# A change to a kernel

A Trainium2 kernel in raw Bass. Each change is traced through the code before it is run; then its result is given, and at the end why.

## The inputs

From the reference program:

~~~python
D_MODEL = 1024
BATCH = 1
SEQ = 512
DEPTH = 2
HEAD_DIM = 64
N_HEADS_TOTAL = D_MODEL // HEAD_DIM
N_HEADS_A = N_HEADS_TOTAL // 4
N_HEADS_B = N_HEADS_TOTAL // 4
N_HEADS_C = N_HEADS_TOTAL // 2
N_KV_C = N_HEADS_C // 4
N_IDX_HEADS = 4
IDX_DIM = HEAD_DIM
TOPK_MAX = 256
WINDOW = 128
BLOCK = 128
ROPE_THETA = 10000.0
NORM_EPS = 1e-6
MIX_WIDTH = N_HEADS_TOTAL * HEAD_DIM
D_FF = -(-8 * D_MODEL // (3 * 256)) * 256
_COLS = (N_HEADS_A * HEAD_DIM, HEAD_DIM, HEAD_DIM,
         N_IDX_HEADS * IDX_DIM, IDX_DIM, N_IDX_HEADS,
         N_HEADS_B * HEAD_DIM, N_HEADS_B * HEAD_DIM, N_HEADS_B * HEAD_DIM,
         N_HEADS_C * HEAD_DIM, N_KV_C * HEAD_DIM, N_KV_C * HEAD_DIM)
IN_COLS = sum(_COLS)
CHUNK = 64
Q_BLOCK = 128
RMS_EPS = 1e-6
SUBLN_EPS = 1e-5
D_MIX = D_MODEL
D_FF_2 = 4 * D_MODEL
DA_WIDTH = D_MIX // 4
DA_V = 64
DA_HEADS = DA_WIDTH // DA_V
DA_QK = DA_V // 2
MLA_WIDTH = D_MIX // 4
MLA_V = 64
MLA_HEADS = MLA_WIDTH // MLA_V
MLA_NOPE = 64
def setup_inputs(seed=0):
    out = dict(first_inputs(seed))
    for name, value in second_inputs(seed + 1).items():
        if name != "x":
            out[name + "_2"] = value
    return out
def setup_inputs(seed=0):
    import zlib
    import numpy as np
    out = dict(_drawn_inputs(seed))
    spreads = {}
    factors = {'ln1': 3.907,
     'ln2': 6.288,
     'qn_a': 8.0,
     'kn_a': 8.0,
     'qn_c': 8.0,
     'kn_c': 8.0,
     'sinks': 22.199,
     'g_out': 5.52,
     'norm_g_2': 16.191,
     'diff_lambda_2': 8.0,
     'diff_subln_g_2': 200.0,
     'mla_q_norm_g_2': 64.0,
     'mla_kv_norm_g_2': 60.127,
     'conv_b_2': 60.176,
     'ssm_norm_g_2': 64.0,
     'b_ada_2': 3.57,
     'a_log_2': 2.69,
     'd_skip_2': 64.0}
    for name, (base, spread) in spreads.items():
        noise = np.random.default_rng([zlib.crc32(name.encode()), seed]).standard_normal(out[name].shape)
        drawn = base * np.exp(spread * noise) if base else spread * noise
        out[name] = jnp.asarray(drawn.astype(out[name].dtype))
    for name, factor in factors.items():
        out[name] = (out[name] * factor).astype(out[name].dtype)
    return out
~~~

## The kernel

This version passes the check below. Parts that the changes do not touch are left out, as marked.

~~~python
import math
from contextlib import ExitStack
import numpy as np
import concourse.bass as bass
from concourse import mybir
F32 = mybir.dt.float32
I32 = mybir.dt.int32
ALU = mybir.AluOpType
ACT = mybir.ActivationFunctionType
AX = mybir.AxisListType
P = 128
SEQ = 512
D = 1024
DEPTH = 2
KT = D // P
QT = SEQ // P
HD = 64
FF1 = 2816
FT1 = FF1 // P
FF2 = 4096
FT2 = FF2 // P
SLAB = 4096
SLOT = SLAB
RING = 2
NEG = -1.0e30
TAKEN = -3.0e38
TOPK = 128
PIECE = 256
PIECES = 6 * D // PIECE
LAYERS = 2 * DEPTH
EPS = 1e-6
TWO_PI = 2.0 * math.pi
ROUND = 1.5 * 2.0 ** 23
PI_A = 6.28125
PI_B = math.floor((TWO_PI - PI_A) * 2.0 ** 22) / 2.0 ** 22
PI_C = TWO_PI - PI_A - PI_B
PI_MAX = 3.1415925
SUB_EPS = 1e-5
MOD_SLABS = 6 * D // 512
MOD_FIRST = 4
MOD_EARLY = 2
HALF1 = (tuple(range(0, 6)), tuple(range(6, 11)))
HALF2 = (tuple(range(0, 8)), tuple(range(8, 16)))
NQ = D // 256
HALF = SEQ // 2
SIDES = (slice(0, HALF), slice(HALF, SEQ))
ORDER = ((0, 1, 2, 3, 4, 5, 6, 7), (0, 4, 1, 5, 2, 6, 3, 7))
C_IDENT, C_ONES, C_BD64, C_ROT64, C_TRI, C_STRICT, C_STRICTNEG, C_CAUSALNEG = (P * i for i in range(8))
C_BAND = 8 * P
C_FOLD = 10 * P
C_COS = 11 * P
C_SIN = C_COS + SEQ
C_SELH = C_SIN + SEQ
C_ROTM = C_SELH
C_DELTA = C_SELH + 8 * P
C_CHUNK = C_DELTA + SEQ
C_MISC = C_CHUNK + SEQ
C_N = C_MISC + 16
def constants():
    c = np.zeros((P, C_N), np.float32)
    i = np.arange(P)
    c[:, C_IDENT:C_IDENT + P] = np.eye(P)
    c[:, C_ONES:C_ONES + P] = 1
    c[:, C_BD64:C_BD64 + P] = (i[:, None] // 64) == (i[None, :] // 64)
    c[:, C_TRI:C_TRI + P] = i[:, None] >= i[None, :]
    c[:, C_STRICT:C_STRICT + P] = i[:, None] < i[None, :]
    c[:, C_STRICTNEG:C_STRICTNEG + P] = np.where(i[:, None] < i[None, :], 0, NEG)
    c[:, C_CAUSALNEG:C_CAUSALNEG + P] = np.where(i[None, :] <= i[:, None], 0, NEG)
    c[:, C_BAND:C_BAND + P] = np.where(i[None, :] > i[:, None], 0, NEG)
    c[:, C_BAND + P:C_BAND + 2 * P] = np.where(i[None, :] <= i[:, None], 0, NEG)
    for m in range(16):
        c[64 + m + 16, C_ROTM + 64 + m] = -1
        c[64 + m, C_ROTM + 64 + m + 16] = 1
    c[:, C_DELTA:C_DELTA + P] = np.eye(P)
    c[:, C_CHUNK + SEQ - P:C_CHUNK + SEQ] = np.where(i[None, :] // 64 <= i[:, None] // 64, 0, NEG)
    inv = (1.0 / (np.float32(10000.0) ** (np.arange(0, HD, 2, dtype=np.float32) / np.float32(HD)))).astype(np.float32)
    ang = np.arange(SEQ, dtype=np.float32)[None, :] * inv[i % 64 // 2][:, None]
    c[:, C_COS:C_COS + SEQ] = np.cos(ang)
    c[:, C_SIN:C_SIN + SEQ] = np.where(i[:, None] % 2 == 0, -np.sin(ang), np.sin(ang))
    for h in range(8):
        c[h, C_SELH + h * P:C_SELH + (h + 1) * P] = 1
    c[:, C_FOLD:C_FOLD + P] = (i[:, None] % 32) == (i[None, :] % 32)
    m = c[:, C_MISC:]
    m[:, 8:12] = (i[:, None] // 32) == np.arange(4)[None, :]
    m[:, 0] = EPS
    m[:, 1] = SUB_EPS
    m[:, 5] = -0.5 * EPS
    m[:, 12] = np.where(i < HD, 1.0 / 16, 1.0)
    for l in range(DEPTH):
        m[:, 2 + l] = 0.8 - 0.6 * np.exp(-0.3 * l)
    inv2 = (1.0 / (np.float32(10000.0) ** (np.arange(0, 32, 2, dtype=np.float32) / np.float32(32)))).astype(np.float32)
    m[64:96, 4] = inv2[np.arange(32) % 16]
    return c
class Signal:
    def __init__(self, sem, per, base=0):
        self.sem, self.per, self.base, self.seen = sem, per, base, 0
    def up(self):
        self.seen += 1
        return self.sem, 1
    def now(self):
        return self.sem, self.base + self.seen
    def after(self, l, k):
        return self.sem, l * self.per + (self.base + k)
    def check(self, times):
        assert self.seen == times * self.per, (self.sem, self.seen, self.per)
class Chain:
    def __init__(self, sem):
        self.sem, self.n = sem, 0
    def up(self):
        self.n += 1
        return self.sem, 1
    def last(self):
        return self.sem, self.n
class Banks:
    def __init__(self, full, free, base):
        self.full, self.free, self.uses = full, free, list(base)
        self.where, self.turn = {}, {}
    def add(self, job, group):
        t = self.turn.get(group, 0)
        self.turn[group] = t + 1
        b = group[t % len(group)]
        self.where[job] = (b, self.uses[b])
        self.uses[b] += 1
    def bank(self, l, job):
        return self.where[(l,) + job][0]
    def has(self, l, job):
        return (l,) + job in self.where
    def before(self, l, job):
        b, n = self.where[(l,) + job]
        return self.free[b], n
    def ready(self, l, job):
        b, n = self.where[(l,) + job]
        return self.full[b], n + 1
    def taken(self, l, job):
        b, n = self.where[(l,) + job]
        return self.free[b], n + 1
MAIN = (0, 1, 2, 3)
SIDE = (4, 5, 6, 7)
PROJ, ROWS, TURN, OUT, SMALL = (0, 1), (2, 3), (4, 5), (6,), (7,)
QI, KI, KA, QA, QB, KB, KC, QC = 0, 2, 3, 4, 6, 8, 10, 12
TILES1 = (0, 1, 2, 10, 12, 13, 14, 15, 4, 5, 6, 7, 8, 9)
NT1 = len(TILES1)
ROPED = [n for n in TILES1 if n not in (6, 7, 8, 9)]
NORMED = [n for n in ROPED if n > 1]
SHARED = (KI, KC)
TURNED_BEHIND = {("v", 0): ROPED[:2], ("kq", 0): ROPED[2:3], ("qa", 0): ROPED[3:6], ("qb", 0): ROPED[6:]}
PAIRED = [i // 2 + HD // 2 * (i % 2) for i in range(HD)]
SLAB_OF_TILE = {n: (("qi", "kq", "qa", "qb")[k // 4], k % 4) for k, n in enumerate(TILES1)}
V_A, V_WI, V_B, V_C, V_N = 0, 64, 68, 324, 452
GROUPS1 = [("c", 4 * kv, 4, i) for kv in range(2) for i in range(QT)]
GROUPS1 += [("a", 0, 4, 0), ("a", 0, 4, 1), ("a", 0, 2, 2), ("a", 2, 2, 2), ("a", 0, 2, 3), ("a", 2, 2, 3)]
NC1 = 2 * QT
def keys_of(group):
    kind, h, nh, i = group
    return list(range(max(i - 1, 0), i + 1)) if kind == "c" else list(range(i + 1))
def chunks_of(group):
    n = group[2] * len(keys_of(group))
    return [(0, min(n, 4))] + ([(4, n)] if n > 4 else [])
def woven(*streams):
    out = []
    for start, end, chunks in streams:
        for n, chunk_ in enumerate(chunks):
            out.append((start + (end - start) * (n + 0.5) / len(chunks), chunk_))
    return [st for _, chunk_ in sorted(out, key=lambda x: x[0]) for st in chunk_]
def group_slots(groups):
    out = []
    for j in range(len(groups) + 3):
        early, late = [], []
        if 0 <= j - 3 < len(groups):
            early.append(("on", groups[j - 3]))
        if j < len(groups):
            early.append(("sc", groups[j]))
        if 0 <= j - 2 < len(groups):
            late.append(("pv", groups[j - 2]))
        if 0 <= j - 1 < len(groups):
            late.append(("tp", groups[j - 1]))
        if 0 <= j - 3 < len(groups):
            late.append(("ot", groups[j - 3]))
        out += [early, late]
    return out
def stick_slots():
    out = []
    for s in range(4 + 4):
        slot = []
        if 0 <= s - 3 < 4:
            slot.append(("bon", s - 3))
        if 0 <= s - 2 < 4:
            slot.append(("bpv", s - 2))
        if s < 4:
            slot += [("bz", s, 0), ("bz", s, 1), ("bl", s)]
        if 0 <= s - 1 < 4:
            slot += [("br", s - 1, 0), ("br", s - 1, 1), ("be", s - 1)]
        if s < 4:
            slot.append(("bs", s))
        if s - 3 in (1, 3):
            slot.append(("bot", (s - 3) // 2))
        out += [[st] for st in slot]
    return out
def ffn_units(halves, wide):
    out = []
    for hf, pairs in enumerate(halves):
        out += [("gu", p, j) for p in pairs for j in range(wide)]
        out += [("dn", hf, m, c) for m in range(NQ) for c in range(2)]
    return out
FFN1, FFN2 = ffn_units(HALF1, 2), ffn_units(HALF2, 1)
def chunk(halves, u):
    if u[0] == "gu":
        return 0, KT // 2
    n = len(halves[u[1]])
    return (0, (n + 1) // 2) if u[3] == 0 else ((n + 1) // 2, n // 2)
def opens(u):
    return u[0] == "gu" or u[3] == 0
def closes(u):
    return u[0] == "gu" or u[3] == 1
def product(u, j):
    return ("p",) + u[:3] + (j,)
SETS1 = [u[:3] for u in FFN1 if closes(u)]
SETS2 = [u[:3] for u in FFN2 if closes(u)]
OPEN1 = [u for u in FFN1 if not closes(u)]
OPEN2 = [u for u in FFN2 if not closes(u)]
def slab_of(blk, u):
    if u[0] == "gu":
        return "gu", u[1] if blk == 1 else u[1] // 2
    return "dn", (u[1], u[2])
def ffn_slabs(blk):
    out = []
    for u in FFN1 if blk == 1 else FFN2:
        if slab_of(blk, u) not in out:
            out.append(slab_of(blk, u))
    return out
PIECE_AT1, PIECE_AT2 = tuple(range(1, 12)) + tuple(range(20, 33)), tuple(range(1, 25))
def ffn_steps(units, wide, when, after):
    o, turn, at = [], 0, None
    for t, u in enumerate(units):
        if when and t == when[-1] + 2:
            o.append(("mb", at))
        o.append(("unit",) + u)
        turn += closes(u)
        if t + 2 < len(units):
            o.append(("S",) + units[t + 2])
        if t in when:
            p = when.index(t)
            o += [("ma", 2 * p), ("ma", 2 * p + 1), ("mt", p)]
        if when and t == when[-1] + 1:
            at = 4 * ((turn + 1) % 2)
            o.append(("mm", at))
        if u[0] == "gu" and u[2] == wide - 1:
            o.append(("turn", u[1]))
        o += after(t)
    return o
def order1(l):
    if l == 0:
        o = [("nq",), ("mg", 0), ("ns", 0)]
        for s in range(1, MOD_FIRST):
            o += [("mg", s), ("mp", s - 1)]
        o += [("mp", MOD_FIRST - 1), ("prep",), ("nh", 0)]
    else:
        o = [("prep",), ("ns", 0), ("nh", 0)]
    rounds = [[("topk", i, r)] for i in range(1, QT) for r in range(TOPK // 8)]
    def tile(m):
        sums = [("pss", TILES1[m - 1])] if 0 <= m - 1 < NT1 and TILES1[m - 1] in NORMED else []
        rope = [("rope", TILES1[m - 2])] if 0 <= m - 2 < NT1 and TILES1[m - 2] in ROPED and m != 4 else []
        if m >= NT1:
            return [sums + rope]
        n = TILES1[m]
        return [[("pj", n, 0)], [("pj", n, 1)] + sums, [("pj", n, 2)], [("proj", n)] + rope]
    for m in range(6):
        if (l, m) == (0, 2):
            o.append(("tables",))
        o += [st for part in tile(m) for st in part]
        if m == 3:
            o += [("rope", KI)] + [("projv", i) for i in range(QT)]
        if m >= 3:
            o += [("idx", m - 2, hp) for hp in range(2)]
        if m >= 4:
            o += [st for chunk_ in rounds[:8] for st in chunk_]
            rounds = rounds[8:]
    dense = []
    for m in range(6, NT1 + 2):
        dense += tile(m)
    o += woven((-0.03, 0.92, dense), (0.37, 1.01, group_slots(range(NC1))),
               (0, 1.15, rounds + [[("seldone", i)] for i in range(1, QT)]))
    mods = []
    if l == 0:
        for s in range(MOD_FIRST, MOD_SLABS):
            mods += [[("mg", s)], [("mp", s)]]
        mods.append([("modb",)])
    o += woven((0, 0.96, stick_slots()), (0.08, 0.95, group_slots(range(NC1, len(GROUPS1)))),
               (0, 0.55, mods), (0.55 if l == 0 else 0.1, 1, [[("wo", 0, n)] for n in range(KT)]))
    for n in range(KT):
        o += [("wo", 1, n, 0), ("xq", n, 0)] + ([("xa", n - 1, 0)] if n > 1 else [])
    o += [("S",) + FFN1[0], ("S",) + FFN1[1]]
    for n in range(KT):
        o += [("wo", 1, n, 1), ("xq", n, 1)] + ([("xa", n - 1, 1)] if n > 1 else [])
        if n == 0:
            o += [("xa", KT - 1, 0)]
        if n == 1:
            o += [("ns", 1, 0), ("nh", 1, 0)]
    o += [("xa", KT - 1, 1), ("early",), ("ns", 1, 1), ("nh", 1, 1), ("tn",)]
    def between(t):
        u = FFN1[t - 1] if t else FFN1[0]
        o = [("xs", 2 * u[2]), ("xs", 2 * u[2] + 1)] if u[0] == "dn" and u[1] == 1 and u[3] == 1 else []
        return o + ([("angles",)] if (l, t) == (DEPTH - 1, len(FFN1) - 3) else [])
    o += ffn_steps(FFN1, 2, PIECE_AT1, between)
    o += [("xs", KT - 2), ("xs", KT - 1)]
    return o
STEPS1 = [order1(l) for l in range(DEPTH)]
SLABS1 = ([("qi", 0), ("v", 0), ("kq", 0), ("qa", 0), ("qb", 0)]
          + [("wo", s) for s in range(2)] + ffn_slabs(1))
LAST1 = {("qi", 0): ("proj", 10), ("v", 0): ("projv", 3), ("kq", 0): ("proj", 15), ("qa", 0): ("proj", 7),
         ("qb", 0): ("proj", 9)}
LAST1.update({("wo", 0): ("wo", 0, KT - 1), ("wo", 1): ("wo", 1, KT - 1, 1)})
LAST1.update({slab_of(1, u): product(u, 3) for u in FFN1 if closes(u)})
LAST1[slab_of(1, FFN1[1])] = product(FFN1[1], 2)
LAST1.update({("mod", s): ("mg", s) for s in range(MOD_SLABS) if not MOD_EARLY <= s < MOD_FIRST})
def plan_banks(layers, jobs_of, full, free, base):
    b = Banks(full, free, base)
    for l, steps in enumerate(layers):
        for st in steps:
            for job, group in jobs_of(st):
                b.add((l,) + job, group)
    return b
def unit_jobs(sets, u):
    n = sets.index(u[:3])
    b = 4 * (n % 2)
    return [(product(u, j), (b + j,)) for j in (range(4) if n > 1 else (1, 2))] if opens(u) else []
def early_jobs(sets):
    return [(product(u, j), (4 * n + j,)) for n, u in enumerate(sets[:2]) for j in (0, 3)]
def jobs1(st):
    kind = st[0]
    if kind == "unit":
        return unit_jobs(SETS1, st[1:])
    if kind == "early":
        return early_jobs(SETS1)
    if kind == "pj":
        return [(("proj", st[1]), PROJ)] if st[2] == 0 else []
    if kind == "projv":
        return [(st, PROJ)]
    if kind == "wo":
        return [(st, PROJ if st[1] else PROJ[:1])]
    if kind == "bpv":
        return [(st, PROJ[1:])]
    if kind == "pv":
        return [(st, OUT)]
    if kind == "sc":
        return [(st + ("even",), ROWS[:1]), (st + ("odd",), ROWS[1:])]
    if kind == "idx":
        return [(st + ("even",), (ROWS[0], TURN[0])), (st + ("odd",), (ROWS[1], TURN[1]))]
    if kind == "bz":
        return [(st + (0,), ROWS[:1]), (st + (1,), ROWS[1:])] if st[2] == 0 else [(st + (0,), ROWS[:1])]
    if kind == "br":
        return [(st + (0,), TURN[:1]), (st + (1,), TURN[1:])] if st[2] == 0 else [(st + (0,), TURN[:1])]
    if kind == "tp":
        return [(st + (j,), TURN[j:j + 1]) for j in range(len(chunks_of(GROUPS1[st[1]])))]
    if kind == "pss":
        return [(st, OUT)]
    if kind in ("ot", "bot"):
        return [(st, SMALL)]
    if kind in ("mg", "mp"):
        return [(st, SIDE if st[1] < MOD_FIRST else SMALL)]
    if kind == "ns":
        return [(st, SIDE[1:3] if st[1:] == (1, 1) else SIDE)]
    if kind == "mm":
        return [(st, (st[1],))]
    return []
W_NG, W_SUBLN, W_QN, W_KVN, W_CW, W_CB, W_DSK, W_SNG, W_DTB, W_ALOG, W_LI, W_LAM = (
    0, 32, 33, 35, 36, 60, 66, 70, 74, 82, 90, 91)
V2_N = W_LAM + 128
V_LN1, V_LN2, V_QNA, V_KNA, V_QNC, V_KNC, V_SINK, V_GOUT, V1_N = 0, 8, 16, 17, 18, 19, 20, 28, 36
S_C = 0
S_BIAS = S_C + 2 * KT
S_V1 = S_BIAS + LAYERS * 6 * KT
S_V2 = S_V1 + DEPTH * V1_N
S_N = S_V2 + DEPTH * V2_N
A_Q, A_K, CQ, CKV, ZT, XRAW, XC, MQ, MK, KR = 0, 2, 4, 6, 7, 11, 17, 23, 27, 31
BC, CC = XC + 4, XC + 5
PROJ2 = [CQ, CQ + 1, CKV, KR, XRAW + 4, XRAW + 5, XRAW, XRAW + 1, XRAW + 2, XRAW + 3, ZT, ZT + 1, ZT + 2, ZT + 3,
         A_Q, A_Q + 1, A_K, A_K + 1]
W_DT, W_MV = 256, 264
GROUPS2 = [("m", 0, 4, 0), ("m", 0, 4, 1), ("m", 0, 2, 2), ("m", 2, 2, 2), ("m", 0, 2, 3), ("m", 2, 2, 3)]
NM2 = len(GROUPS2)
GROUPS2 += [("d", h, 2, i) for i in (0, 1) for h in range(2)] + [("d", h, 1, i) for i in (2, 3) for h in range(4)]
TURNS2 = [g for g, (c, h, nh, i) in enumerate(GROUPS2) if c == "m" or h % 2]
MO = (CQ, CQ + 1)
Y0 = [XRAW + t for t in range(6)] + [MQ, MQ + 1]
SUMS2 = [(("cqss",), 0), (("cqss",), 1), (("kvss",), 1), (("sn", 0), 0), (("sn", 0), 1), (("sn", 1), 0), (("sn", 1), 1)]
NS2 = len(SUMS2)
SUMS2 += [(("post", 0, 0), 1)] * KT + [(("post", 0, 1), 1)] * KT + [(("post", 1), 1)] * KT
def turn_of(g):
    return next(k for k, t in enumerate(TURNS2) if t >= g)
def head_of(group, hh):
    return group[1] + (hh if group[0] == "m" else 2 * hh)
def group_slots2(groups):
    out = []
    for j in range(len(groups) + 3):
        early, late = [], []
        if 0 <= j - 3 < len(groups):
            early.append(("on", groups[j - 3]))
        if 0 <= j - 1 < len(groups) and GROUPS2[groups[j - 1]][0] == "d":
            early.append(("cb", groups[j - 1]))
        if j < len(groups):
            early.append(("sc", groups[j]))
        if 0 <= j - 2 < len(groups):
            late.append(("pv", groups[j - 2]))
        if 0 <= j - 1 < len(groups):
            late.append(("tp", groups[j - 1]))
        if 0 <= j - 3 < len(groups) and groups[j - 3] in TURNS2:
            late.append(("ot", groups[j - 3]))
        out.append([early, late])
    return out
def tile2(n):
    return [[("proj", 3)]] if n == 3 else [[("pj", n, 0)], [("pj", n, 1)], [("pj", n, 2)], [("proj", n)]]
def order2(l):
    o = [("nq",), ("prep",), ("ns", 0), ("nh", 0)]
    for n in range(6, 10):
        o += [st for c in tile2(n) for st in c] + [("conv", n - 6)]
    o += [st for c in tile2(4) for st in c] + [("conv", 4)]
    o += [("projv", 0), ("projv", 1), ("projv", 2), ("projv", 3)]
    o += [st for c in tile2(5) for st in c] + [("conv", 5), ("dt",), ("silu", 0)]
    dense = [c for n in range(4) for c in tile2(n)]
    dense[8] += [("cqss",)]
    dense += [[("kvss",), ("kr",)]]
    dense += [c for n in range(10, 14) for c in tile2(n)]
    dense += [[("silu", 1)]] + [[("mq", h)] for h in range(4)] + [[("mk", h)] for h in range(4)]
    dense += [[("mqr", h)] for h in range(4)] + [[("mv", i)] for i in range(QT)]
    scans = [[("dtt",)]] + [[("xd", i)] for i in range(QT)] + [[("G", g, st)] for g in range(2) for st in range(QT)]
    scans += [[("da", 0)]]
    for h in range(10):
        if h < 7:
            scans.append([("da", h + 1)])
        if h < 8:
            scans += [[("scan", h, st)] for st in range(QT)]
        if h >= 2 and h % 2 == 0:
            scans.append([("y", (h - 2) // 2)])
        if h >= 3 and h % 2 == 1:
            scans.append([("yo", (h - 3) // 2)])
    o += woven((0.03, 1.1, dense), (0.1, 0.93, scans))
    slots = group_slots2(range(len(GROUPS2)))
    keys = [c for n in range(14, 18) for c in tile2(n)]
    o += woven((0.01, 1, keys), (-0.15, 0.53, [[("sz",)], [("sn", 0)], [("sn", 1)]]),
               (0.1, 1, [c for slot in slots[:NM2] for c in slot]))
    o += woven((0.25, 1, [[("wo", 0, n)] for n in range(KT)]), (-0.15, 1.07, [c for slot in slots[NM2:] for c in slot]))
    for n in range(KT):
        o += [("wo", 1, n, 0)] + ([("ys", 0, n - 1, 0)] if n else [])
    o += [("wo", 1, 0, 1), ("ys", 0, KT - 1, 0), ("wo", 1, 1, 1), ("ys", 0, 0, 1), ("post", 0, 0)]
    todo = [[("xu", k, 0), ("xq", k, 0)] for k in range(KT)]
    for n in range(2, KT):
        m = KT * (n - 1) // (KT - 2)
        o += [("wo", 1, n, 1), ("ys", 0, n - 1, 1)] + [st for c in todo[KT * (n - 2) // (KT - 2):m] for st in c]
    o += [("ys", 0, KT - 1, 1), ("ns", 1, 0), ("post", 0, 1), ("nh", 1, 0)]
    o += [("S",) + FFN2[0], ("S",) + FFN2[1]]
    o += [st for k in range(KT) for st in (("xu", k, 1), ("xq", k, 1))] + [("early",), ("ns", 1, 1), ("nh", 1, 1), ("tn",)]
    def sums(t):
        u = FFN2[t - 1] if t else FFN2[0]
        return [(s, 1, n) for s in ("ys", "yg") for n in (2 * u[2], 2 * u[2] + 1)] if u[0] == "dn" and u[1] == 1 and u[3] == 1 else []
    o += ffn_steps(FFN2, 1, PIECE_AT2 if l < DEPTH - 1 else (), sums)
    o += [(s, 1, n) for s in ("ys", "yg") for n in (KT - 2, KT - 1)] + [("post", 1)]
    return o
STEPS2 = [order2(l) for l in range(DEPTH)]
SLABS2 = ([("xbc", 0), ("bv", 0), ("cq", 0), ("z", 0), ("mix", 0), ("aqk", 0)]
          + [("wo", s) for s in range(2)] + ffn_slabs(2))
LAST2 = {("xbc", 0): ("proj", 9), ("bv", 0): ("projv", 3), ("cq", 0): ("proj", 2), ("z", 0): ("proj", 13),
         ("mix", 0): ("mv", 3), ("aqk", 0): ("proj", 17)}
LAST2.update({("wo", 0): ("wo", 0, KT - 1), ("wo", 1): ("wo", 1, KT - 1, 1)})
LAST2.update({slab_of(2, u): product(u, 3) for u in FFN2 if closes(u)})
LAST2[slab_of(2, FFN2[1])] = product(FFN2[1], 2)
WIDTHS = {(1, "mod"): SLAB, (1, "qi"): SLAB, (1, "v"): KT * V_N, (1, "kq"): SLAB, (1, "qa"): SLAB, (1, "qb"): SLAB // 2,
          (1, "wo"): SLAB, (1, "gu"): SLAB, (2, "cq"): SLAB, (2, "bv"): KT * (P + 296), (2, "mix"): 1280,
          (2, "xbc"): SLAB, (2, "z"): SLAB, (2, "aqk"): SLAB, (2, "wo"): SLAB, (2, "gu"): SLAB}
def width(blk, kind, s):
    if kind == "dn":
        return 512 * len((HALF1, HALF2)[blk - 1][s[0]])
    return WIDTHS[(blk, kind)]
def jobs2(st):
    kind = st[0]
    if kind == "unit":
        return unit_jobs(SETS2, st[1:])
    if kind == "early":
        return early_jobs(SETS2)
    if kind == "pj":
        return [(("proj", st[1]), PROJ)] if st[2] == 0 else []
    if st == ("proj", 3) or kind in ("projv", "mq", "mk", "mv", "wo"):
        return [(st, PROJ)]
    if kind in ("xd", "G"):
        return [(st, ROWS)]
    if kind == "y":
        return [(st, TURN)]
    if kind in ("cqss", "kvss", "kr", "mqr", "dtt"):
        return [(st, OUT + SMALL)]
    if kind in ("sn", "ot"):
        return [(st, SMALL)]
    if kind == "sc":
        return [(st + ("even",), ROWS[:1]), (st + ("odd",), ROWS[1:])]
    if kind == "tp":
        return [(st + (j,), TURN[j:j + 1]) for j in range(len(chunks_of(GROUPS2[st[1]])))]
    if kind == "pv":
        return [(st, OUT)]
    if kind == "mm":
        return [(st, (st[1],))]
    if kind in ("ns", "post"):
        return [(st, SIDE[1:3] if st == ("ns", 1, 1) else SIDE)]
    return []
def pieces_behind(blk):
    out, q = {}, 0
    slabs = ffn_slabs(blk)
    when = (PIECE_AT1, PIECE_AT2)[blk - 1]
    for n, key in enumerate(slabs):
        out[key] = [p for p in range(q, 2 * PIECES) if when[p // 2] <= 2 * n]
        q += len(out[key])
    assert q == 2 * PIECES
    return out
BEHIND1 = pieces_behind(1)
BEHIND2 = pieces_behind(2)
ALL_SLABS = []
# ... lines 515 to 521 left out
EARLY_SLABS = [(1, 0, "mod", s) for s in range(MOD_EARLY, MOD_FIRST)]
class Slabs:
    def __init__(self, block, landed):
        self.landed, self.block = landed, block
        self.at = {key: (n % RING, 16 * (n // RING + 1)) for n, key in enumerate(ALL_SLABS)}
    def slot(self, l, key):
        return self.at[(self.block, l) + key][0]
    def ready(self, l, key):
        slot, count = self.at[(self.block, l) + key]
        return self.landed[slot], count
def build(nc, A, out):
    ctx = ExitStack()
    with ctx:
        def sb(name, shape, dt=F32):
            return ctx.enter_context(nc.sbuf_tensor(name, shape, dt))
        def sem(name):
            return ctx.enter_context(nc.semaphore(name))
# ... lines 539 to 543 left out
        U = sb("U", [P, 32, SEQ])
        VT = sb("VT", [P, QT, 520])
        SPT = sb("SPT", [P, 6, SEQ])
# ... lines 547 to 575 left out
        bank = [ctx.enter_context(nc.psum_tensor(f"bank{i}", [P, SEQ], F32)) for i in range(8)]
# ... lines 577 to 582 left out
        def quarters(t, k):
            return t.rearrange("p (k n) -> p k n", k=k)
# ... lines 585 to 588 left out
        def early_slab(j):
            return U[:, 8 + 8 * j:16 + 8 * j, :].rearrange("p a b -> p (a b)")
        def hidden_turned(n, j):
            c = 2 * n * SEQ + j * n * HALF
            return quarters(flat_u[:, c:c + n * HALF], n)
        def y_tile(n):
            return U[:, 28 + n, :] if n < 4 else yB[:, n - 4, :]
# ... lines 596 to 610 left out
        def moving(blk, u):
            if u[0] == "gu":
                lo, hi, t = hT[:, 0:4, :], hT[:, 4:8, :], turned
            else:
                n = len((HALF1, HALF2)[blk - 1][u[1]])
                c0, kp = chunk((HALF1, HALF2)[blk - 1], u)
                lo, hi = U[:, c0:c0 + kp, :], U[:, n + c0:n + c0 + kp, :]
                t = [hidden_turned(n, j)[:, c0:c0 + kp, :] for j in range(3)]
            return lo[:, :, 0:HALF], hi[:, :, 0:HALF], hi[:, :, HALF:SEQ], lo[:, :, HALF:SEQ], t
        def hidden(blk, u):
            pairs = next(h for h in (HALF1, HALF2)[blk - 1] if u[1] in h)
            i = pairs.index(u[1])
            return i, len(pairs) + i, len(pairs)
# ... lines 624 to 627 left out
        PT = U[:, 0:16, :]
# ... lines 629 to 637 left out
        Z = [flat_b[:, 1280 * j:1280 * j + 1280] for j in range(2)]
        SP = [flat_b[:, 1280 * j:1280 * j + 1280] for j in range(2, 4)]
        OC = U[:, 28:32, :]
        XQ = U[:, 0:8, :]
# ... lines 642 to 646 left out
        def mixing(h, s):
            w = (flat_m[:, 0:1280], flat_m[:, 1280:2560], flat_p[:, 0:1280])
            if h % 4 < 3:
                return w[h % 4][:, tri[s]:tri[s + 1]]
            return flat_m[:, 2560:3072] if s == 0 else flat_p[:, 768 + tri[s]:768 + tri[s + 1]]
        def out_of(g):
            c, h0, nh, i = GROUPS2[g]
            t = turn_of(g)
            o = onat[t % 2]
            if c == "m":
                return t, o[:, 0:HD * nh].rearrange("p (h d) -> p h d", h=nh)
            if nh == 2:
                return t, o.rearrange("p (t e d) -> p t e d", t=2, e=2)[:, :, h0, :]
            return t, o[:, HD * (h0 % 2):HD * (h0 % 2) + HD].rearrange("p (h d) -> p h d", h=1)
# ... lines 661 to 679 left out
        def sig(name, per, base=0):
            return Signal(sem(name), per, base)
        s1 = dict(
# ... lines 683 to 694 left out
            un=sig("out_normed", len(GROUPS1)),
            sx=sig("slab_sums", len(FFN1)), ud=sig("chunk_done", len(OPEN1)), ht=sig("h_turned", 16),
            gd=sig("gate_done", FT1), ut=sig("hidden_turned", FT1 // 2),
            xd=sig("x_updated", NQ), xs=sig("next_squares", KT), xa=sig("next_squares_added", KT - 3),
# ... lines 699 to 731 left out
        def head_turned(l, n):
            k = roped_at[n]
            return halves_turned[k % 2], 32 * (l * (len(ROPED) // 2) + k // 2 + 1)
        def x_ready(l, k):
            return s2["x"].after(l, k + 1)
# ... lines 737 to 747 left out
            def piece(m, q):
                h = KT // 2 * PIECE
                sp.dma_start(stage[q % 2].rearrange("p k n -> p (k n)"),
                             A["mod_pieces"][m, q // 2, :, h * (q % 2):h * (q % 2) + h]).then_inc(mland[q % 2], 16)
# ... lines 752 to 798 left out
        def _(pool):
            pool.memset(cz[:, :, :], 0.0).then_inc(cz_clear, 1)
            def unit_done(blk, l, u):
                if u in (FFN1, FFN2)[blk - 1][:2]:
                    return (bk1 if blk == 1 else bk2).ready(l, product(u, 1))
                if closes(u):
                    return (bk1 if blk == 1 else bk2).ready(l, product(u, 3))
                return s1["ud"].after(l, OPEN1.index(u) + 1) if blk == 1 else s2["ud"].after(l, OPEN2.index(u) + 1)
            def slab_sums(blk, l, n):
                u = (FFN1, FFN2)[blk - 1][n]
                sl, s = ((sl1, s1), (sl2, s2))[blk - 1]
                a11, a12, a21, a22, (e1, e2, e4) = weights(blk, l, u, n)
                pool.wait_ge(*sl.ready(l, slab_of(blk, u)))
                if n >= 2:
                    pool.wait_ge(*unit_done(blk, l, (FFN1, FFN2)[blk - 1][n - 2]))
                elif blk == 1:
                    pool.wait_ge(*bk1.ready(l, ("wo", 1, 0, 0)))
# ... lines 816 to 823 left out
            def pool_link(ins):
                ins.then_inc(*pool_order.up())
                pool.wait_ge(*pool_order.last())
            for l in range(DEPTH):
                for st in STEPS1[l]:
# ... lines 829 to 863 left out
                    elif kind == "S":
                        slab_sums(1, l, FFN1.index(st[1:]))
                        if (l, st[1:]) == (DEPTH - 1, FFN1[2]):
                            pool.dma_start(posi[64:96, :], A["positions_2"].broadcast_to([32, SEQ])).then_inc(pos_in, 16)
            total = tmp[:, 0, :]
            def add_squares(l, w, n):
                c = SIDES[w] if w < 2 else slice(0, SEQ)
                pool.wait_ge(*s2["psq"].after(l, NS2 + KT * w + n + 1))
                if n > 1:
                    pool.wait_ge(*s2["sa"].now())
                pool.tensor_tensor(total[:, c], sqb[:, NS2 % 2, c] if n == 1 else total[:, c], sqb[:, (NS2 + n) % 2, c],
                                   ALU.add).then_inc(*s2["sa"].up())
# ... lines 876 to 890 left out
        def _(pe):
# ... lines 892 to 899 left out
            def gemm(dst, lhs, rhs, n, ready=None):
                for k in range(n):
                    if ready:
                        pe.wait_ge(*ready(k))
                    mm = pe.matmul(dst, lhs(k), rhs(k), start=(k == 0), stop=(k == n - 1))
                return mm
            def mod_product(folded_at, dst):
                pe.wait_ge(*folded_at)
                return pe.matmul(dst[:, 0:8 * PIECES], cst[:, C_FOLD:C_FOLD + P], mod_sums, start=True, stop=True)
# ... lines 909 to 914 left out
                def part(j, c, lhs, rhs, begin, end, ready=None):
                    for k in range(kp):
                        if ready:
                            pe.wait_ge(*ready(k))
                        mm = pe.matmul(into[j][:, c:c + HALF], lhs[:, k, :], rhs[:, k, :], start=(begin and k == 0),
                                       stop=(end and k == kp - 1))
                    return mm
# ... lines 922 to 949 left out
            def closing_sums(l, dst):
                pe.wait_ge(*s1["xa"].after(l, KT - 3))
                pe.matmul(dst[:, :], ones, hT[:, 0, :], start=True, stop=False)
                for k in (KT - 2, KT - 1):
                    pe.wait_ge(*s1["xs"].after(l, k + 1))
                    mm = pe.matmul(dst[:, :], ones, hT[:, k, :], start=False, stop=(k == KT - 1))
                return mm
            def first_pair(blk, l, rest):
                bk, s, sl = (bk1, s1, sl1) if blk == 1 else (bk2, s2, sl2)
                units = (FFN1, FFN2)[blk - 1][:2]
                w = [weights(blk, l, u, n) for n, u in enumerate(units)]
                b11, b21, b22, f1, (f2, f3, f4) = moving(blk, units[0])
                def part(n, j, c, lhs, rhs, end, ready):
                    b = bk.bank(l, product(units[n], j))
                    for k in range(KT // 2):
                        pe.wait_ge(*ready(k))
                        mm = pe.matmul(bank[b][:, c:c + HALF], lhs[:, k, :], rhs[:, k, :], start=(k == 0),
                                       stop=(k == KT // 2 - 1))
                    if end:
                        mm.then_inc(full[b], 1)
# ... lines 970 to 990 left out
            for l in range(DEPTH):
                for st in STEPS1[l]:
# ... lines 993 to 1001 left out
                    elif kind == "unit":
                        u = st[1:]
                        n = FFN1.index(u)
                        left = None
                        if u[0] == "dn" and u[2] == 0:
# ... lines 1007 to 1395 left out
        def _(act):
            def first_product(bk, sets, l, u):
                n = sets.index(u[:3])
                act.wait_ge(*bk.ready(l, product(u, 0)))
                if n >= 2:
                    act.wait_ge(*bk.taken(l, ("p",) + sets[n - 2] + (3,)))
                b = bk.bank(l, product(u, 0))
                act.activation(first[n % 2], bank[b][:, 0:HALF], ACT.Copy).then_inc(free[b], 1)
# ... lines 1404 to 1407 left out
            for l in range(DEPTH):
# ... lines 1409 to 1411 left out
                for st in STEPS1[l]:
# ... lines 1413 to 1595 left out
                    elif kind == "xs":
                        k = st[1]
                        act.wait_ge(*s1["xd"].after(l, k // 2 + 1))
                        act.activation(hT[:, k, :], xT[:, k, :], ACT.Square).then_inc(*s1["xs"].up())
                    elif kind == "angles":
                        act.wait_ge(pos_ready, 1)
                        act.activation(tab[64:96, :, :], tab[64:96, :, :], ACT.Sin).then_inc(pos_ready, 1)
# ... lines 1603 to 1621 left out
                def root(job, r, scale, e, done, c=slice(0, SEQ)):
                    act.wait_ge(*bk2.ready(l, job))
                    b = bk2.bank(l, job)
                    act.activation(rb[:, r, c], bank[b][:, c], ACT.Ln, bias=e, scale=scale).then_inc(free[b], 1)
                    act.wait_ge(*bk2.taken(l, job))
                    act.activation(rb[:, r, c], rb[:, r, c], ACT.Exp, scale=-0.5).then_inc(*done)
# ... lines 1628 to 1818 left out
        def _(dve):
            def link(ins):
                ins.then_inc(*dve_order.up())
                dve.wait_ge(*dve_order.last())
# ... lines 1823 to 1845 left out
            def mod_fold(p, done):
                link(dve.transpose(mod_turned, acc[p % 2]))
                ins = dve.tensor_reduce(mod_sums[:, 8 * p:8 * p + 8], mod_turned.rearrange("p (b i) -> p b i", i=32), AX.X,
                                        ALU.add)
                if p == PIECES - 1:
                    ins.then_inc(*done.up())
                else:
                    link(ins)
            def mod_take(bk, l, st, bias, done):
                job, turned = ("mm", st[1]), sqb[:, 0, 0:8 * PIECES].rearrange("p (j q) -> p j q", q=4)
                dve.wait_ge(*bk.ready(l, job))
                dve.tensor_tensor(turned, bank[st[1]][:, 0:8 * PIECES].rearrange("p (j q) -> p j q", q=4),
                                  cst[:, C_MISC + 8:C_MISC + 12].unsqueeze(1).broadcast_to([P, 2 * PIECES, 4]),
                                  ALU.mult).then_inc(free[st[1]], 1)
                dve.wait_ge(*bk.taken(l, job))
                link(dve.tensor_reduce(modN[:, :], turned, AX.X, ALU.add))
                dve.tensor_tensor(modN[:, :], modN[:, :], bias, ALU.add).then_inc(*done.up())
                dve.wait_ge(*done.now())
            def turn(lo, hi, t, ready):
                b11, b12, b21, b22 = lo[:, 0:HALF], lo[:, HALF:SEQ], hi[:, 0:HALF], hi[:, HALF:SEQ]
                link(dve.tensor_tensor(t[1], b22, b12, ALU.subtract))
                link(dve.tensor_tensor(b12, b12, b11, ALU.subtract))
                link(dve.tensor_tensor(t[0], b22, b12, ALU.subtract))
                dve.tensor_tensor(t[2], b21, t[0], ALU.subtract).then_inc(*ready)
# ... lines 1870 to 1904 left out
            def set_turn(bk, u):
                return (SETS1 if bk is bk1 else SETS2).index(u[:3]) % 2
            dve.wait_ge(cst_in, 16)
            def root_step(v, r, t):
                link(dve.tensor_tensor(t, r, r, ALU.mult))
                link(dve.scalar_tensor_tensor(t, t, -0.5, v, ALU.mult, ALU.mult))
                link(dve.scalar_tensor_tensor(r, t, 1.5, r, ALU.add, ALU.mult))
            for l in range(DEPTH):
# ... lines 1913 to 1918 left out
                for st in STEPS1[l]:
# ... lines 1920 to 1965 left out
                    elif kind == "tn":
                        turn_first(l, s1)
                    elif kind == "angles":
                        dve.wait_ge(pos_in, 16)
                        rows = slice(64, 96)
# ... lines 1971 to 2273 left out
                        def tap(j):
                            return vec[:, W_CW + 6 * j + t:W_CW + 6 * j + t + 1]
# ... lines 2276 to 2431 left out
def tiled(w):
    return np.ascontiguousarray(w.reshape(w.shape[0] // P, P, w.shape[1]).transpose(1, 0, 2)).reshape(P, -1)
def down_slab(w, pairs, m):
    rows = [2 * p for p in pairs] + [2 * p + 1 for p in pairs]
    w = w[:, 256 * m:256 * m + 256].reshape(-1, P, 256)[rows]
    return np.ascontiguousarray(w.transpose(1, 0, 2)).reshape(P, -1)
def slab(inputs, blk, l, kind, s):
    def cols(name, *spans):
        return tiled(np.concatenate([inputs[name][l][:, a:b] for a, b in spans], axis=1))
    if kind == "mod":
        return tiled(inputs["w_mod"][l][:, 512 * s:512 * s + 512])
    def heads(w):
        return w.reshape(w.shape[0], -1, HD)[:, :, PAIRED].reshape(w.shape)
# ... lines 2445 to 2481 left out
    def by_part(v):
        return v.reshape(-1, P).T
# ... lines 2484 to 2513 left out
def kernel(**inputs):
# ... lines 2515 to 2526 left out
    A = {name[3:]: nc.dram_tensor(name, a.shape, mybir.dt.from_np(a.dtype), kind="ExternalInput").ap()
         for name, a in arrays.items()}
    out = nc.dram_tensor("out_x", (1, SEQ, D), F32, kind="ExternalOutput").ap()
# ... lines 2530 to 2532 left out
~~~

## The check

Each version is built for the chip and then run in the instruction-level simulator with its race detector on. The run must end, and the outputs must be finite and agree with the reference within bounds. A version can fail by a data race, a semaphore race, a deadlock, NaN or inf, wrong values, a read of memory that it has not written, or a refusal by the build. The simulator fills memory that was never written with NaN and refuses most reads of bytes that still belong to an earlier tile. The race detector takes semaphore waits and drains, with what follows from them, as order. Queue order serves between TensorE's matmuls and transposes, except in the row-tile case below; on another engine it does not order a compute instruction's write after an earlier compute instruction's read, whatever the distance. It also counts as data races, when nothing orders them, two engines on one PSUM bank and 32-partition quadrant, reads included; two matmuls from different row tiles of one tiling mode into one bank and quadrant; and two Pool instructions in which different Q7 cores both read or both write the same 16 partitions, the cores being counted from each operand's start partition. A wait on an engine's compute instruction covers its earlier compute instructions. Most reads of SBUF or PSUM bytes last written under another tensor's name are refused, padding included.

## Change 1, to the kernel above

~~~diff
--- before.py
+++ after.py
@@ -228,7 +228,8 @@
         if slab_of(blk, u) not in out:
             out.append(slab_of(blk, u))
     return out
-PIECE_AT1, PIECE_AT2 = tuple(range(1, 12)) + tuple(range(20, 33)), tuple(range(1, 25))
+PIECE_AT1 = tuple(range(1, 11)) + (12, 14, 16, 18) + tuple(range(20, 29)) + (30,)
+PIECE_AT2 = tuple(range(1, 25))
 def ffn_steps(units, wide, when, after):
     o, turn, at = [], 0, None
     for t, u in enumerate(units):
@@ -300,7 +301,7 @@
     def between(t):
         u = FFN1[t - 1] if t else FFN1[0]
         o = [("xs", 2 * u[2]), ("xs", 2 * u[2] + 1)] if u[0] == "dn" and u[1] == 1 and u[3] == 1 else []
-        return o + ([("angles",)] if (l, t) == (DEPTH - 1, len(FFN1) - 3) else [])
+        return o + ([("angles",)] if (l, t) == (DEPTH - 1, PIECE_AT1[-1] + 2) else [])
     o += ffn_steps(FFN1, 2, PIECE_AT1, between)
     o += [("xs", KT - 2), ("xs", KT - 1)]
     return o
~~~

### Trace

1. The hunks.
   - Hunk 1 rewrites `PIECE_AT1`. It touches the `ma`/`mt`/`mm`/`mb` steps of block 1, `BEHIND1`, the two `stage` buffers with `mland`, `acc`, `mod_sums`, `modN`, `sqb[:, 0]`, and the PSUM bank of `mm`.
   - Hunk 2 moves `("angles",)` of layer 1. It touches `tab[64:96]`, `posi`, `pos_in` and `pos_ready`.

2. Lengths. `FFN1` is 12 gu units (0 to 11), 8 dn (12 to 19), 10 gu (20 to 29) and 8 dn (30 to 37). The old tuple has 11 + 13 = 24 entries. The new one has 10 + 4 + 9 + 1 = 24, and `PIECES` is 6·1024/256 = 24. `when.index(t)` therefore gives p = 0..23 once each: p = 9 at t=10, 10 at t=12, 13 at t=18, 14 at t=20, 22 at t=28, 23 at t=30. The parity sequence for `acc[p % 2]` is unchanged.

3. Do all half pieces still get loaded? `pieces_behind(1)` has 19 slabs, and slab n starts at unit 2n. Slab 1 takes when<=2 (p = 0, 1, half pieces 0 to 3). Slab 5 reaches when=10, slab 6 gets t=12 alone, slab 9 gets t=18, and slab 15 gets t=30. Slabs 16 to 18 get nothing. q ends at 48, so `assert q == 2 * PIECES` holds.

4. Can the loading queue deadlock? The halves of piece p reuse the buffers of piece p-1. Behind slab 6 the t=12 halves need the `ma` of t=10, which needs slab 5. Behind slab 7 the t=14 halves need the `ma` of t=12, which needs slab 6. Behind slab 15 the t=30 halves need t=28, which is slab 14. The buffer release never needs a slab queued later than the piece. In the other direction, an odd t such as 27 gets its data behind slab 14, whose slot was slab 12's, last used at unit 25. That is earlier too. The release wait itself is in left-out lines; no cycle shows in these dependencies.

5. Where does `mm` go? It follows unit 31 now, formerly unit 33. Through unit 31, `turn` = 12 + 4 + 10 + 1 = 27, so `at = 4 * (28 % 2)` = 0. Unit 31 closes set 26, whose banks start at 4·(26%2) = 0. Formerly turn = 28 gave bank 4 and set 27, also bank 4. The relation is the same with the parity flipped. `at` is computed here.

6. Do the bank counts follow? In `plan_banks`, bank 0 sees set 26 product 0 (opened at unit 30), then `mm`, then set 28 product 0 at unit 34. ScalarE frees the first by `act.activation(first[n % 2], ...).then_inc(free[b], 1)`. `mod_take` frees `mm` with `.then_inc(free[st[1]], 1)`. The plan has the `mm` writer wait for the first and set 28 wait for the second, so two engines' increments of `free[0]` are separated through TensorE. `jobs1` maps `mm` to `(st[1],)`, and `mod_take` uses the same `st[1]`. The count that block 2 starts from is in left-out lines; `add` counts per bank.

7. Does a cycle arise at unit 31? `mm` needs set 26's first product copied, and that copy needs set 24's product 3 taken. It also needs `mod_sums` after the p=23 fold at t=30. All precede it. VectorE's `mb`, ahead of unit 32, needs only `mm`. No step needs a later unit.

8. Is `mod_sums` complete? `mod_fold` raises `done` only at `p == PIECES - 1`, from VectorE's t=30 step. Earlier folds are closed by `link`. `mod_product` waits on `folded_at`.

9. Does the earlier `mb` overwrite a live value? It writes `sqb[:, 0, 0:192]` and `modN`. The old `mb` before unit 34 already preceded the x updates of units 35 and 37, so a `modN` still needed by those updates would have been damaged before. Only units 32 and 33 newly follow it, and they are the same kind of down product. ScalarE's `xs` steps write `hT`, not `sqb`.

10. Are pieces during units 12 to 18 safe for memory? Half 0 of block 1 occupies `U` up to slot 12 + 9 = 21. `PIECE_AT2` already runs pieces through down units 8 to 15 with `U` filled to slot 28. `recombine` and the layout of `stage` and `acc` are left out and get no guess.

11. `angles`: 30 + 2 = 32, formerly 35. `mb` is emitted before unit 32 and `angles` after it, so `mb` still comes first. The position DMA is issued at `S` of `FFN1[2]`, emitted at t=0, and VectorE has `dve.wait_ge(pos_in, 16)`. ScalarE's `Sin` has `act.wait_ge(pos_ready, 1)`. Block 1's rope readers of `tab` all precede the FFN. At t=32 ScalarE does `xs` 0 and 1, which need only `xd` of unit 31; VectorE's angles need nothing from ScalarE's later steps.

12. Weighing. No fault is found in the printed lines. The riskiest new access is `mm` in bank 0 between sets 26 and 28. The computed `at` and `b.add((l,) + job, group)` give it the right place and counts. Residual risk lies in the hidden scratch of `angles` and of `recombine`. The forecast is a pass.

Verdict before the run: it passes the check (chance of passing: 88 in 100).

### Result

The version passed the check. It also gave the right result on a Trainium2 chip.

## Why change 1 passed

A near version deadlocked:

~~~text
DeadlockException: Deadlock detected!
simulate(): machine quiescent with 6 timeline(s) still parked — deadlock:
  Core 0: DVE waits for ACT, ACT waits for DVE.
  Core 0: DVE is stuck at I-21062 (EventSemaphore, just before kernel.py:1892): bank_free4 (Sem112) is 115 and must be >= 116. ACT I-13940 (Activation, kernel.py:1404) would add 1, but comes 7 instructions after I-13929, where ACT is stuck; 35 more instructions would add to it.
  Core 0: ACT is stuck at I-13929 (EventSemaphore, just before kernel.py:1622): mod_taken (Sem192) is 2 and must be >= 3. DVE I-21123 (TensorTensor, kernel.py:1863) would add 1, but comes 39 instructions after I-21062, where DVE is stuck.
[cut]
~~~

From that version to this one:

~~~diff
--- before.py
+++ after.py
@@ -230,5 +230,5 @@
     return out
 PIECE_AT1 = tuple(range(1, 11)) + (12, 14, 16, 18) + tuple(range(20, 29)) + (30,)
-PIECE_AT2 = tuple(range(1, 7)) + tuple(range(8, 23)) + (24, 26, 28)
+PIECE_AT2 = tuple(range(1, 25))
 def ffn_steps(units, wide, when, after):
     o, turn, at = [], 0, None
~~~

The place most easily broken is the pair `("mm", at)` and `("mb", at)`, which moves with the tuple's last entry. In block 1 the last entry falls from 32 to 30. `mm` follows unit 31 with `turn` 27 and bank 0, and `mb` comes before unit 32, ahead of the first `xs` steps. The copies and VectorE updates that `mb` must follow therefore come earlier. The printed ScalarE `xs` waits only on `s1["xd"]`.

The near version differs only in `PIECE_AT2`, whose last entry is 28. It puts `mb` before unit 30, while `sums` issues the first `ys`/`yg` steps after unit 26. The message has ScalarE waiting for `mod_taken` 3, which `mod_take`'s last addition raises, 39 VectorE instructions beyond the point where VectorE is stuck. VectorE waits there for `bank_free4` 116, and the `first_product` copy comes 7 instructions after ScalarE's wait. The stuck units are likely 26/27, set 21 on bank 4; both waiting sites are left out.

With `tuple(range(1, 25))`, `mb` stands before unit 26, so it precedes those steps. The rule, from code and message, is that VectorE's `mb` must precede any VectorE work needing a ScalarE instruction queued behind the `mod_taken` wait.

The trace in hindsight. The forecast was right. Steps 5 to 7 decided it: the computed bank (27 closed sets, bank 0), the per-bank counts and the absence of a dependence on a later unit. Recounted: 38 units, 24 entries, 48 half pieces over 19 slabs, set 26 on bank 0. Step 7 never asked which ScalarE step waits for `mod_taken`, the cycle that caught the near version; moving `mb` earlier in block 1 does not delay that signal. Steps 4, 9 and 10 lean on left-out lines (the `stage` release, the `modN` readers, the scratch layout). The pass settles those doubts and the `angles` scratch for the simulator's run; the chip's right result is separate evidence.

To carry over. When a schedule tuple's last entry places a producer step, compare its new position with the first step on another engine that waits for its signal, and check whether the producer's engine must first pass work queued behind that wait.
